# A block of recurrent mixing, spatial gating, cross-attention and gated feed-forward

A Trainium2 kernel in raw Bass, and a series of changes to it. Each change is traced through the code, then its result is given.

The kernel takes 2048 tokens through an input projection and a tail, each in two halves of 1024 tokens, with a recurrent mixer and a spatial gate over sixteen chunks of 128 tokens between them. The sync engine streams weight tiles in pairs through `w_raw`; the scalar engine makes the high part `w_hi`, the pool engine the remainder `w_lo`, and the tensor engine multiplies into the eight PSUM banks of `ps`. The vector and scalar engines empty PSUM and, with the pool engine, do the norms, gates and residual sums, while `zT` and `yT` in DRAM carry results between the phases. All five engines run in one `Block` and are ordered by counting semaphores, with thresholds computed from the loop indices. `half_end` separates the halves, and DMA semaphores such as `z_st0` and `fin_st0` tell when a staging buffer may be overwritten.

## The inputs

The reference program's inputs, by name, type and shape:

~~~text
x: float32 [1, 2048, 1024]
mem: float32 [1, 256, 1024]
norm1_g: float32 [1, 1024]
w_in: float32 [1, 1024, 2816]
shift_mu: float32 [1, 1792]
w0: float32 [1, 512]
w_lora_up: float32 [1, 64, 512]
a0: float32 [1, 512]
a_lora_up: float32 [1, 64, 512]
g_lora_up: float32 [1, 128, 512]
k_k: float32 [1, 512]
k_a: float32 [1, 512]
r_k: float32 [1, 8, 64]
lnx_w: float32 [1, 512]
lnx_b: float32 [1, 512]
sgu_ln_w: float32 [1, 512]
sgu_ln_b: float32 [1, 512]
w_spatial: float32 [1, 8, 128, 128]
b_spatial: float32 [1, 8, 128]
w_out: float32 [1, 1024, 1024]
norm2_g: float32 [1, 1024]
mem_norm_g: float32 [1, 1024]
wq_x: float32 [1, 1024, 1024]
wk_x: float32 [1, 1024, 1024]
wv_x: float32 [1, 1024, 1024]
wo_x: float32 [1, 1024, 1024]
norm3_g: float32 [1, 1024]
w_gate: float32 [1, 1024, 2816]
w_up: float32 [1, 1024, 2816]
w_down: float32 [1, 2816, 1024]
norm_f_g: float32 [1024]
~~~

## The kernel

This version passes the check below. Parts that the changes do not touch are left out, as marked.

~~~python
from contextlib import ExitStack
import concourse.bass as bass
from concourse import mybir
ALU = mybir.AluOpType
ACT = mybir.ActivationFunctionType
F32 = mybir.dt.float32
F32R = mybir.dt.float32r
U8 = mybir.dt.uint8
ds = bass.ds
P = 128
T = 2048
D = 1024
KT = D // P
TB = 1024
HALVES = T // TB
BANK = 512
NB = TB // BANK
MEM = 256
XH, XD = 4, 256
FF_TILES = 2816 // P
FF_GROUPS = (8, 8, 6)
assert sum(FF_GROUPS) == FF_TILES
RH, RN = 8, 64
L = 128
CHUNKS = T // L
HG = 4
LEVELS = (1, 2, 4, 8, 16, 32, 64)
DECAY = float(__import__("math").exp(-0.5))
SHIFT_TILES = 14
IN_TILES = 22
RMS_EPS, LN_EPS, LNX_EPS = 1e-6, 1e-5, 64e-5
PAIRS_MEM = 8
PAIRS_IN = IN_TILES // 2
PAIRS_OUT = 4
PAIRS_TAIL = 3 * PAIRS_OUT + FF_TILES + len(FF_GROUPS) * PAIRS_OUT
Q_IN = PAIRS_MEM
Q_TAIL = Q_IN + HALVES * PAIRS_IN
ROW_IN = 2 * PAIRS_MEM
ROW_TAIL = ROW_IN + IN_TILES
G_IN, G_ATT, G_FF, G_FINAL, G_MEM = range(5)
def hybrid_block_kernel(nc, xT, memT, gains, weights, shift_mu, w_lora, a_lora, g_lora, head_cols,
                        kk_rows, lnx_rows, kk_cols, rk_cols, w_spatialT, b_spatial, sgu_ln, consts, cen,
                        head_rows, head_mean, scan_reset, lower_masks, tri_masks, outT):
    with ExitStack() as ctx:
        base = (nc.sbuf_base + 63) // 64 * 64
        used = {}
        def place(name, shape, dt, off):
            size = 1
            for n in shape[1:]:
                size *= n
            size *= 1 if dt == U8 else 4
            used[name] = base + off + size
            return nc.alloc_sbuf_tensor_at(name, list(shape), dt, offset=base + off)
        sems = {}
        def sem(name):
            sems[name] = ctx.enter_context(nc.semaphore(name))
            return sems[name]
        KB = 1024
        OX, OA, OB, OW, OS = 0, 32 * KB, 96 * KB, 160 * KB, 184 * KB
# ... lines 60 to 93 left out
        zT = nc.dram_tensor("zT", [IN_TILES * 2, RN, T], F32, kind="Internal").ap()
        yT = nc.dram_tensor("yT", [16, RN, T], F32, kind="Internal").ap()
        kT_d = nc.dram_tensor("kT_d", [P, KT * MEM], F32, kind="Internal").ap()
        v_d = nc.dram_tensor("v_d", [P, 2 * D], F32, kind="Internal").ap()
        zT_t = zT.rearrange("(m two) r t -> m (two r) t", two=2)
        yT_t = yT.rearrange("(k two) r t -> (two r) k t", two=2)
        ps = ctx.enter_context(nc.psum_tensor("ps", [P, 8, BANK], F32))
        roff = [0]
        def rw(name, shape, dt=F32):
            size = 1
            for n in shape[1:]:
                size *= n
            size = size * (1 if dt == U8 else 4)
            t = place(name, shape, dt, roff[0])
            roff[0] += (size + 31) // 32 * 32
            assert roff[0] <= OS + 20 * KB, (name, roff[0])
            return t
        low_in = place("low_in", [P, len(LEVELS) * 2 * HG * RN], F32, 0)
        tri_in = place("tri_in", [P, 2 * HG * L], F32, len(LEVELS) * 2 * HG * RN * 4)
        zin = [rw(f"zin{i}", [RN, 3, RH, L]) for i in range(2)]
        wd = [rw(f"wd{i}", [RN + 1, L]) for i in range(2)]
        ad = [rw(f"ad{i}", [RN + 1, L]) for i in range(2)]
        gd = [rw(f"gd{i}", [P, L]) for i in range(2)]
        su = [rw("su", [RN, RH, L])] * 2
        sv = [rw(f"sv{i}", [P, 4, L]) for i in range(2)]
# ... lines 119 to 180 left out
        for n, end in used.items():
            assert end <= nc.sbuf_usable_end, (n, end)
        for n in ("const_in w_raw0 w_raw1 w_hi_done w_lo_done job_done job_out act_in act_ready sq_done sumsq_done "
                  "stat_ps stat_rt rstd_done z_ext_done z_dif_done z_out_done z_st0 z_st1 carry_done zero_done "
                  "gelu_done kv_done v_tr v_trc kv_store kv_in q_done x_new sum_first act_hi act_lo gate_s gate_a up_s prod "
                  "prod_hi prod_lo s_ps s_max s_neg s_exp s_rcp s_nrm p_tr p_ev o_ps o_hi o_lo fin fin_st0 fin_st1 y_in half_end "
                  "rconst rconst_done masks_done su_in zin0 zin1 lora_in lw_ps la_ps lg_ps sw_done a_done gate_done ksq_done kn_ps kn_rt kn_mx kn_rc "
                  "kb_ps kk_done cum_done cumc_done cume_done w_done wend_done kmix_done knew_done kt_done bv_done bt_done qq_done "
                  "rr_done rk_done bon_ps bon_sb bonb_ps bon_v bonus_done vtr ktr btr vtc ktc btc "
                  "id_done sc_b sc_k sc_a ev_sc x_ps x_ev tu_ps tu_ev h0_done rhs_ps rhs_ev sa_ps sa_ev h_ps h_add h_new "
                  "y_ps y_ev yc_ps yc_cp yc_sq yv_ps yv_rt yv_rc yb_ps yn_done yb_done yo_done y_st "
                  "sg_tr sg_bn sg_ag sg_rt sg_rc sg_vh sg_lw sg_lb sg_ps sg_mx sg_out sg_st met_pe met_dve end_pool end_act end_pe end_dve").split():
            sem(n)
        S = sems
        def slot(j):
            return ps[:, 2 * j:2 * j + 2, :]
        def flat(ap):
            return ap.rearrange("p a b -> p (a b)")
        def left(t, b, h0, n):
            return t[:, h0 * L:(h0 + n) * L].rearrange("p (n two b) -> p n two b", two=2, b=b)[:, :, 0, :]
        def right(t, b, h0, n):
            return t[:, h0 * L:(h0 + n) * L].rearrange("p (n two b) -> p n two b", two=2, b=b)[:, :, 1, :]
        def heads(b0, rows=RN):
            return ps[0:rows, b0:b0 + 2, :].rearrange("p a (h t) -> p (a h) t", t=L)
        def met(eng):
            eng.sem_inc(S["met_pe" if eng.engine == mybir.EngineType.PE else "met_dve"], 1)
        block = ctx.enter_context(nc.Block())
        @block.sync
        def _(sp):
            def load_pair(pair, row, first=False):
                for u in range(2):
                    if not first:
                        sp.wait_ge(S["w_lo_done"], 2 * pair + u - 1)
                    sp.dma_start(w_raw[:, u:u + 1, :, :].rearrange("p a k m -> p a (k m)"),
                                 weights[ds(row + u, 1)].rearrange("a p n -> p a n")
                                 ).then_inc(S[f"w_raw{u}"], 16)
            for dst, src in ((cst, consts), (gain, gains), (mu, shift_mu)):
                sp.dma_start(dst[:], src).then_inc(S["const_in"], 16)
            sp.dma_start(mem_raw[:], memT.rearrange("k p t -> p k t")).then_inc(S["act_in"], 16)
            load_pair(0, 0, first=True)
            with sp.Fori(1, PAIRS_MEM) as i:
                load_pair(i, 2 * i)
            sp.wait_ge(S["kv_done"], 8)
# ... lines 224 to 226 left out
            sp.wait_ge(S["kv_store"], 32)
            with sp.Fori(0, HALVES) as hf:
                sp.wait_ge(S["half_end"], hf + 1)
                sp.dma_start(in_raw[:], xT[:, :, ds(hf * TB, TB)].rearrange("k p t -> p k t")
                             ).then_inc(S["act_in"], 16)
                load_pair(Q_IN + hf * PAIRS_IN, ROW_IN)
                def store_z(i, base_count):
                    for u in range(2):
                        if i is None:
                            continue
                        sp.wait_ge(S["z_out_done"], hf * IN_TILES + 2 * i + u + 1)
                        sp.dma_start(zT_t[ds(2 * i + u, 1), :, ds(hf * TB, TB)].rearrange("a p t -> p a t"),
                                     z_out[:, u:u + 1, :]).then_inc(S[f"z_st{u}"], 16)
                with sp.Fori(1, PAIRS_IN) as i:
                    load_pair(Q_IN + hf * PAIRS_IN + i, ROW_IN + 2 * i)
                    store_z(i - 1, 0)
                for u in range(2):
                    sp.wait_ge(S["z_out_done"], hf * IN_TILES + IN_TILES - 1 + u)
                    sp.dma_start(zT_t[IN_TILES - 2 + u:IN_TILES - 1 + u, :, ds(hf * TB, TB)].rearrange("a p t -> p a t"),
                                 z_out[:, u:u + 1, :]).then_inc(S[f"z_st{u}"], 16)
            for u in range(2):
                sp.wait_ge(S[f"z_st{u}"], 16 * HALVES * PAIRS_IN)
            sp.wait_ge(S["job_out"], 2 * Q_TAIL)
            for dst, src in ((wl, w_lora), (al, a_lora), (gl, g_lora), (hc, head_cols), (kkr, kk_rows), (lnr, lnx_rows),
                             (hr, head_rows), (kkc, kk_cols), (rkc, rk_cols), (hm, head_mean), (cent, cen),
                             (reset, scan_reset), (low_in, lower_masks), (tri_in, tri_masks)):
                sp.dma_start(dst[:], src).then_inc(S["rconst"], 16)
            sp.dma_start(wsr, w_spatialT).then_inc(S["rconst"], 16)
            sp.dma_start(bsp[:], b_spatial.partition_broadcast(RN)).then_inc(S["rconst"], 16)
            sp.dma_start(sln[:], sgu_ln.partition_broadcast(P)).then_inc(S["rconst"], 16)
            def load_chunk(c, par, first):
                if not first:
                    for e in ("pool", "act", "pe", "dve"):
                        sp.wait_ge(S["end_" + e], c - 1)
                n = S[f"zin{par}"]
                at_c = ds(c * L, L)
                for s in range(3):
                    sp.dma_start(zin[par][:, s, :, :], zT[s * RH:(s + 1) * RH, :, at_c].rearrange("h r t -> r h t")).then_inc(n, 16)
                sp.dma_start(wd[par][0:RN, :], zT[24, :, at_c]).then_inc(n, 16)
                sp.dma_start(ad[par][0:RN, :], zT[25, :, at_c]).then_inc(n, 16)
                sp.dma_start(gd[par][:], zT_t[13, :, at_c]).then_inc(n, 16)
                sp.dma_start(sv[par][:], zT_t[18:22, :, at_c].rearrange("m p t -> p m t")).then_inc(n, 16)
            def load_u(c, first=False):
                if not first:
                    sp.wait_ge(S["sg_out"], c)
                sp.dma_start(su[0][:], zT[28:36, :, ds(c * L, L)].rearrange("h r t -> r h t")).then_inc(S["su_in"], 16)
            def store_chunk(c):
                sp.wait_ge(S["yo_done"], c + 1)
                sp.dma_start(yT[0:8, :, ds(c * L, L)].rearrange("h r t -> r h t"), y_out[:]).then_inc(S["y_st"], 16)
                sp.wait_ge(S["sg_out"], c + 1)
                sp.dma_start(yT[8:16, :, ds(c * L, L)].rearrange("h r t -> r h t"), s_out[:]).then_inc(S["sg_st"], 16)
            sp.wait_ge(S["masks_done"], 2)
            load_chunk(0, 0, True)
            load_u(0, True)
            load_chunk(1, 1, True)
            store_chunk(0)
            load_u(1)
            store_chunk(1)
# ... lines 285 to 295 left out
            with sp.Fori(0, HALVES) as hf:
                base_q = Q_TAIL + hf * PAIRS_TAIL
                sp.wait_ge(S["half_end"], HALVES + 2 + hf)
                sp.dma_start(in_raw[:], yT_t[:, :, ds(hf * TB, TB)]).then_inc(S["y_in"], 16)
                sp.dma_start(x[:], xT[:, :, ds(hf * TB, TB)].rearrange("k p t -> p k t")).then_inc(S["y_in"], 16)
# ... lines 301 to 307 left out
                with sp.Fori(0, KT // 2) as i:
                    for u in range(2):
                        sp.wait_ge(S["fin"], hf * KT + 2 * i + u + 1)
                        sp.dma_start(outT[ds(2 * i + u, 1), :, ds(hf * TB, TB)].rearrange("k p t -> p k t"),
                                     work[:, u:u + 1, :]).then_inc(S[f"fin_st{u}"], 16)
            for u in range(2):
                sp.wait_ge(S[f"fin_st{u}"], 16 * HALVES * KT // 2)
        @block.gpsimd
        def _(pool):
            def split_pair(pair):
                for u in range(2):
                    split_job(pair, u)
            def split_job(pair, u):
                pool.wait_ge(S["w_hi_done"], 2 * pair + u + 1)
                pool.tensor_tensor(w_lo[:, u, :, :], w_raw[:, u, :, :], w_hi[:, u, :, :].bitcast(F32),
                                   ALU.subtract).then_inc(S["w_lo_done"], 1)
            def square_tile(src, count, first, k_expr):
                if first:
                    pool.tensor_tensor(sumsq[:, 0:src.shape[-1]], src, src, ALU.mult).then_inc(S["sumsq_done"], 1)
                else:
                    pool.wait_ge(S["sumsq_done"], count[1])
                    pool.tensor_tensor(sq[:, 0:src.shape[-1]], src, src, ALU.mult).then_inc(S["sq_done"], 1)
                    pool.wait_ge(S["sq_done"], count[0])
                    pool.tensor_tensor(sumsq[:, 0:src.shape[-1]], sumsq[:, 0:src.shape[-1]], sq[:, 0:src.shape[-1]],
                                       ALU.add).then_inc(S["sumsq_done"], 1)
            pool.memset(carry[:], 0.0).then_inc(S["zero_done"], 1)
            pool.memset(eps[:, 0:1], RMS_EPS).then_inc(S["zero_done"], 1)
            pool.memset(eps[:, 1:2], LN_EPS).then_inc(S["zero_done"], 1)
            pool.memset(eps[:, 2:3], LNX_EPS).then_inc(S["zero_done"], 1)
            pool.wait_ge(S["act_in"], 16)
            square_tile(mem_raw[:, 0, :], None, True, 0)
            for k in range(1, KT):
                square_tile(mem_raw[:, k, :], (k, k), False, k)
            with pool.Fori(0, PAIRS_MEM) as i:
                split_pair(i)
            with pool.Fori(0, HALVES) as hf:
                pool.wait_ge(S["act_in"], 32 + 16 * hf)
                pool.wait_ge(S["stat_ps"], 1 + hf)
                square_tile(in_raw[:, 0, :], None, True, 0)
                for k in range(1, KT):
                    square_tile(in_raw[:, k, :], ((1 + hf) * (KT - 1) + k, (1 + hf) * KT + k), False, k)
                with pool.Fori(0, PAIRS_IN) as i:
                    split_pair(Q_IN + hf * PAIRS_IN + i)
            pool.wait_ge(S["rconst"], 16 * 17)
            pool.memset(ws[:], 0.0).then_inc(S["rconst_done"], 1)
            for t in (at, rb, qk, rkm):
                pool.memset(t[:], 0.0).then_inc(S["rconst_done"], 1)
            pool.memset(xm[:], 0.0).then_inc(S["rconst_done"], 1)
            pool.memset(h_st[:], 0.0).then_inc(S["rconst_done"], 1)
            pool.wait_ge(S["rconst_done"], 7)
            for par in range(2):
                pool.wait_ge(S["rconst_done"], 7 + 2 * par)
                pool.memset(wd[par][RN:RN + 1, :], 1.0).then_inc(S["rconst_done"], 1)
                pool.wait_ge(S["rconst_done"], 8 + 2 * par)
                pool.memset(ad[par][RN:RN + 1, :], 1.0).then_inc(S["rconst_done"], 1)
            def mixer(c, par, first):
                r_in, k_in = zin[par][:, 0, :, :], zin[par][:, 1, :, :]
                pool.wait_ge(S["cumc_done"], c + 1)
                pool.wait_ge(S["sw_done"], 2 * c + 2)
                pool.wait_ge(S["cum_done"], c + 1)
                pool.tensor_tensor(cum_e[:], cum_c[:], sig_w[:], ALU.subtract).then_inc(S["cume_done"], 1)
                pool.wait_ge(S["kmix_done"], 8 * c + 8)
                pool.tensor_tensor(k_new[:], k_in, k_mix[:], ALU.mult).then_inc(S["knew_done"], 1)
                pool.wait_ge(S["knew_done"], c + 1)
                if not first:
                    pool.wait_ge(S["bon_ps"], c)
                pool.tensor_tensor(rk[:], r_in, k_new[:], ALU.mult).then_inc(S["rk_done"], 1)
                pool.wait_ge(S["kk_done"], 2 * c + 2)
                pool.wait_ge(S["a_done"], 2 * c + 2)
                pool.wait_ge(S["kmix_done"], 8 * c + 8)
                pool.tensor_tensor(b_vec[:], kk[:], a_t[:], ALU.mult).then_inc(S["bv_done"], 1)
                pool.wait_ge(S["w_done"], 4 * c + 3)
                pool.wait_ge(S["rk_done"], c + 1)
                pool.tensor_tensor(kt[par][:], k_new[:], w_neg[:], ALU.mult).then_inc(S["kt_done"], 1)
                pool.tensor_tensor(qr[par][:, :, 1, :], r_in, w_inc[:], ALU.mult).then_inc(S["rr_done"], 1)
                pool.wait_ge(S["bon_v"], 2 * c + 2)
                pool.tensor_tensor(bonus[par][:], bonus[par][:], hc[:, 2, :].unsqueeze(2).to_broadcast([RN, RH, L]),
                                   ALU.add).then_inc(S["bonus_done"], 1)
                pool.wait_ge(S["sg_vh"], c + 1)
                pool.tensor_tensor(v_ln[:], v_hat[:], sln[:, 0, :], ALU.mult).then_inc(S["sg_lw"], 1)
                pool.wait_ge(S["sg_lw"], c + 1)
                pool.tensor_tensor(v_lnb[:], v_ln[:], sln[:, 1, :], ALU.add).then_inc(S["sg_lb"], 1)
                pool.wait_ge(S["sg_mx"], 2 * c + 2)
                pool.wait_ge(S["su_in"], 16 * (c + 1))
                pool.tensor_tensor(s_out[:], s_mix[:], su[par][:], ALU.mult).then_inc(S["sg_out"], 1)
                pool.wait_ge(S["yn_done"], 2 * c + 2)
                pool.wait_ge(S["bonus_done"], c + 1)
                pool.tensor_tensor(y_b[:], y_n[:], bonus[par][:], ALU.add).then_inc(S["yb_done"], 1)
                pool.wait_ge(S["yb_done"], c + 1)
                pool.wait_ge(S["gate_done"], 2 * c + 2)
                if not first:
                    pool.wait_ge(S["y_st"], 16 * c)
                pool.tensor_tensor(y_out[:], y_b[:], gate[par][:], ALU.mult).then_inc(S["yo_done"], 1)
                pool.wait_ge(S["yo_done"], c + 1)
                pool.sem_inc(S["end_pool"], 1)
# ... lines 403 to 412 left out
                def squares(n, i, u, k, first=False):
                    pool.wait_ge(S["x_new"], base_x + n * KT + k + 1)
                    if first:
                        pool.wait_ge(S["stat_ps"], done + n)
                    square_tile(x[:, ds(k, 1), :] if not isinstance(k, int) else x[:, k:k + 1, :],
                                ((done + n) * (KT - 1) + k, (done + n) * KT + k), first, k)
# ... lines 419 to 439 left out
        def _(act):
            def hi(pair, u, first=False):
                act.wait_ge(S[f"w_raw{u}"], 16 * (pair + 1))
                if not first:
                    act.wait_ge(S["job_done"], 2 * pair + u - 1)
                act.activation(w_hi[:, u, :, :], w_raw[:, u, :, :], ACT.Copy).then_inc(S["w_hi_done"], 1)
            def split_rms(n, stat_cols=TB):
                act.wait_ge(S["stat_ps"], n + 1)
                act.activation(sq_rt(stat_cols), stat_psum(stat_cols), ACT.Sqrt, bias=eps[:, 0:1], scale=1.0 / D
                               ).then_inc(S["stat_rt"], 1)
            def sq_rt(cols):
                return rstd[:, 0:cols]
            def stat_psum(cols):
                return ps[:, 4:6, :].rearrange("p a b -> p (a b)")[:, 0:cols]
            act.wait_ge(S["zero_done"], 4)
            act.wait_ge(S["const_in"], 48)
            act.wait_ge(S["act_in"], 16)
# ... lines 457 to 465 left out
            with act.Fori(0, HALVES) as hf:
                act.wait_ge(S["act_in"], 32 + 16 * hf)
                act.wait_ge(S["job_done"], 2 * (Q_IN + hf * PAIRS_IN))
                for k in range(KT):
                    act.activation(a_hi[:, k, :], in_raw[:, k, :], ACT.Copy, scale=gain[:, G_IN, k:k + 1]
                                   ).then_inc(S["act_hi"], 1)
                q0 = Q_IN + hf * PAIRS_IN
                hi(q0, 0)
                hi(q0, 1)
                act.wait_ge(S["job_out"], 2 * q0)
                split_rms(1 + hf)
                with act.Fori(1, SHIFT_TILES // 2 + 1) as i:
                    hi(q0 + i, 0)
                    hi(q0 + i, 1)
                def gelu(i, u):
                    m = 2 * i + u
                    act.wait_ge(S["z_ext_done"], hf * IN_TILES + m + 1)
                    act.wait_ge(S[f"z_st{u}"], 16 * (hf * PAIRS_IN + i))
                    act.activation(z_out[:, u, :], z_ext[:, u, 1:TB + 1], ACT.Gelu_apprx_tanh).then_inc(S["z_out_done"], 1)
                with act.Fori(SHIFT_TILES // 2 + 1, PAIRS_IN) as i:
                    for u in range(2):
                        hi(q0 + i, u)
                        gelu(i - 1, u)
                for u in range(2):
                    gelu(PAIRS_IN - 1, u)
            def mixer(c, par, first):
                k_in = zin[par][:, 1, :, :]
                half_c = i_of[0]
                act.wait_ge(S[f"zin{par}"], 16 * 7 * (1 if isinstance(c, int) else half_c + 1))
                act.activation(wd[par][0:RN, :], wd[par][0:RN, :], ACT.Tanh).then_inc(S["lora_in"], 1)
                act.activation(gd[par][:], gd[par][:], ACT.Sigmoid).then_inc(S["lora_in"], 1)
                if not first:
                    act.wait_ge(S["yv_ps"], c)
                act.activation(k_sq[:], k_in, ACT.Square).then_inc(S["ksq_done"], 1)
                for dst, src_ps, done in ((sig_w, "lw_ps", "sw_done"), (a_t, "la_ps", "a_done")):
                    if not first:
# ... lines 502 to 513 left out
                for hh in range(2):
                    act.wait_ge(S["lg_ps"], 2 * c + hh + 1)
                    act.activation(gate[par][:, HG * hh:HG * hh + HG, :], ps[0:RN, 6 + hh, :].rearrange("p (h t) -> p h t", t=L),
                                   ACT.Copy).then_inc(S["gate_done"], 1)
                act.wait_ge(S["kn_ps"], c + 1)
                act.activation(n8[:, 0, :], ps[0:RH, 6, 0:L], ACT.Sqrt).then_inc(S["kn_rt"], 1)
                act.wait_ge(S["sg_ag"], c + 1)
                act.activation(bn[:, 8:9], bn[:, 7:8], ACT.Sqrt, bias=eps[:, 1:2]).then_inc(S["sg_rt"], 1)
                act.wait_ge(S["cumc_done"], c + 1)
                if not first:
                    act.wait_ge(S["bt_done"], c)
                    act.wait_ge(S["kt_done"], c)
                act.activation(w_neg[:], cum_c[:], ACT.Exp, scale=DECAY).then_inc(S["w_done"], 1)
                act.wait_ge(S["cume_done"], c + 1)
                act.activation(w_inc[:], cum_c[:], ACT.Exp, scale=-DECAY).then_inc(S["w_done"], 1)
                act.activation(w_mid[par][:], cum[:, :, RN - 1], ACT.Exp, scale=-DECAY).then_inc(S["w_done"], 1)
                act.wait_ge(S["cume_done"], c + 1)
                act.activation(w_exc[:], cum_e[:], ACT.Exp, scale=-DECAY).then_inc(S["w_done"], 1)
                act.wait_ge(S["w_done"], 4 * c + 4)
                act.activation(w_end[par][:], w_inc[:, :, L - 1], ACT.Copy).then_inc(S["wend_done"], 1)
# ... lines 534 to 571 left out
                act.sem_inc(S["end_act"], 1)
            act.wait_ge(S["rconst_done"], 11 + 3)
            i_of = [0]
            mixer(0, 0, True)
# ... lines 576 to 582 left out
            with act.Fori(0, HALVES) as hf:
# ... lines 584 to 593 left out
                def split_x(n, k, dst, g):
                    act.wait_ge(S["x_new"], base_x + n * KT + k + 1)
                    act.activation(dst[:, ds(k, 1), :] if not isinstance(k, int) else dst[:, k:k + 1, :],
                                   x[:, ds(k, 1), :] if not isinstance(k, int) else x[:, k:k + 1, :], ACT.Copy,
                                   scale=gain[:, g, ds(k, 1)] if not isinstance(k, int) else gain[:, g, k:k + 1]
                                   ).then_inc(S["act_hi"], 1)
                def residual_phase(n, first_q, dst, g):
                    with act.Fori(1, PAIRS_OUT) as i:
                        for u in range(2):
                            hi(first_q + i, u)
                            split_x(n, 2 * i - 2 + u, dst, g)
                    for u in range(2):
                        hi(first_q + PAIRS_OUT, u)
                        split_x(n, KT - 2 + u, dst, g)
                residual_phase(0, q0, b_hi, G_ATT)
                act.wait_ge(S["half_end"], HALVES + 2 + hf)
                split_rms(n0)
                with act.Fori(1, PAIRS_OUT) as i:
# ... lines 612 to 626 left out
                def probs_out(unit):
                    act.wait_ge(S["p_tr"], hf * 8 + unit + 1)
                    if unit >= 2:
                        act.wait_ge(S["o_ps"], hf * 8 + unit - 1)
                    act.activation(probT[:, unit % 2, :, :], ps[:, 4:6, :], ACT.Copy).then_inc(S["p_ev"], 1)
                def out_hi(unit):
                    h, nb = unit // NB, unit % NB
                    act.wait_ge(S["o_ps"], hf * 8 + unit + 1)
                    act.activation(b_hi[:, 2 * h:2 * h + 2, nb * BANK:(nb + 1) * BANK], ps[:, 6:8, :], ACT.Copy
                                   ).then_inc(S["o_hi"], 1)
# ... lines 637 to 644 left out
                def product(f_all, f):
                    act.wait_ge(S["gate_s"], hf * FF_TILES + f_all + 1)
                    act.activation(work[:, 0, :], work[:, 0, :], ACT.Silu).then_inc(S["gate_a"], 1)
                    act.wait_ge(S["prod"], hf * FF_TILES + f_all + 1)
                    act.activation(b_hi[:, ds(f, 1), :] if not isinstance(f, int) else b_hi[:, f:f + 1, :],
                                   work[:, 1:2, :], ACT.Copy).then_inc(S["prod_hi"], 1)
# ... lines 651 to 668 left out
        def _(pe):
# ... lines 670 to 683 left out
            def stats(n, cols=TB):
                pe.wait_ge(S["sumsq_done"], KT * (n + 1))
                for nb in range(max(1, cols // BANK)):
                    w = min(cols, BANK)
                    mm = pe.matmul(ps[:, 4 + nb, 0:w], ones, sumsq[:, nb * w:(nb + 1) * w], start=True, stop=True)
                mm.then_inc(S["stat_ps"], 1)
# ... lines 690 to 715 left out
            def mixer(c, par, first):
                v_in = zin[par][:, 2, :, :]
                pe.wait_ge(S["lora_in"], 2 * c + 2)
                pe.wait_ge(S["ksq_done"], c + 1)
                if not first:
                    pe.wait_ge(S["sg_mx"], 2 * c)
# ... lines 722 to 736 left out
                mm.then_inc(S["sg_tr"], 1)
                pe.wait_ge(S["gate_done"], 2 * c + 2)
                met(pe)
                for h in range(RH):
                    mm = pe.matmul(ps[0:RH, 6, 0:L], kkc2[:, h, :], k_sq[:, h, :], start=(h == 0), stop=(h == RH - 1))
                mm.then_inc(S["kn_ps"], 1)
                pe.wait_ge(S["kn_rc"], c + 1)
                for hh in (1, 0):
                    met(pe)
# ... lines 746 to 843 left out
                        pe.matmul(o, sa_t[:, hd, :], rb[:, hd, :], start=True, stop=False)
                        pe.matmul(o, v_tok[par][:, hd, :], rkm[:, hd, :], start=False, stop=False)
                        mm = pe.matmul(o, h_0[:, hd, :], qr[par][:, hd, 1, :], start=False, stop=True)
                    mm.then_inc(S["y_ps"], 1)
                for hh in range(2):
                    pe.wait_ge(S["y_ev"], 2 * c + hh + 1)
                    met(pe)
                    mm = pe.matmul(ps[0:RN, 2 + hh, :], cent[:], y_raw[:, HG * hh:HG * hh + HG, :], start=True, stop=True)
                    mm.then_inc(S["yc_ps"], 1)
                pe.wait_ge(S["yc_sq"], 2 * c + 2)
                pe.wait_ge(S["h_add"], c + 1)
                met(pe)
                for h in range(RH):
# ... lines 857 to 873 left out
                pe.sem_inc(S["end_pe"], 1)
            pe.wait_ge(S["rconst_done"], 11 + 3)
            mixer(0, 0, True)
            mixer(1, 1, False)
# ... lines 878 to 881 left out
            with pe.Fori(0, HALVES) as hf:
                q0 = Q_TAIL + hf * PAIRS_TAIL
                n0 = 1 + HALVES + 3 * hf
                lo0 = KT * (1 + HALVES) + 3 * KT * hf
                def phase(first_q, pairs, hi_in, lo_in, kn, stat=None):
                    job(first_q, 0, hi_in, lo_in, kn)
                    if stat is not None:
                        stats(stat)
                    job(first_q, 1, hi_in, lo_in, kn)
                    with pe.Fori(1, pairs) as i:
                        job(first_q + i, 0, hi_in, lo_in, kn)
                        job(first_q + i, 1, hi_in, lo_in, kn)
# ... lines 894 to 909 left out
                def turn(unit):
                    pe.wait_ge(S["s_nrm"], 4 * (hf * 8 + unit + 1))
                    if unit:
                        pe.wait_ge(S["p_ev"], hf * 8 + unit)
                    for mt in range(2):
                        for t in range(4):
                            mm = pe.transpose(ps[:, 4 + mt, t * P:(t + 1) * P], prob[:, unit % 2, t, mt * P:(mt + 1) * P], ident)
                    mm.then_inc(S["p_tr"], 1)
# ... lines 918 to 938 left out
                for gi, n in enumerate(FF_GROUPS):
                    phase(q0 + at_q, n, a_hi, a_lo, KT, n0 + 1 if gi == 0 else None)
                    f0 += n
                    pe.wait_ge(S["prod_lo"], hf * FF_TILES + f0)
# ... lines 943 to 945 left out
        @block.vector
        def _(dve):
            def root_to_rstd(n, cols=TB):
                dve.wait_ge(S["stat_rt"], n + 1)
                dve.reciprocal(rstd[:, 0:cols], rstd[:, 0:cols]).then_inc(S["rstd_done"], 1)
                dve.wait_ge(S["rstd_done"], n + 1)
                met(dve)
            dve.wait_ge(S["const_in"], 48)
            for k in range(KT):
                dve.wait_ge(S["act_hi"], k + 1)
                dve.scalar_tensor_tensor(a_lo[:, k, 0:MEM], mem_raw[:, k, :], gain[:, G_MEM, k:k + 1],
                                         a_hi[:, k, 0:MEM].bitcast(F32), ALU.mult, ALU.subtract).then_inc(S["act_lo"], 1)
            root_to_rstd(0, MEM)
# ... lines 959 to 972 left out
            with dve.Fori(0, HALVES) as hf:
# ... lines 974 to 979 left out
                def z_tile(i, u, shift):
# ... lines 981 to 993 left out
                    met(dve)
                    dve.tensor_copy(carry[:, ds(k, 1)], z_ext[:, u, TB:TB + 1]).then_inc(S["carry_done"], 1)
                    dve.tensor_tensor(work[:, u, :], z_ext[:, u, 0:TB], z_ext[:, u, 1:TB + 1], ALU.subtract
                                      ).then_inc(S["z_dif_done"], 1)
                    dve.wait_ge(S["z_dif_done"], hf * SHIFT_TILES + m + 1)
                    dve.wait_ge(S["carry_done"], hf * SHIFT_TILES + m + 1)
                    dve.wait_ge(S[f"z_st{u}"], 16 * (hf * PAIRS_IN + i))
                    dve.scalar_tensor_tensor(z_out[:, u, :], work[:, u, :], mu[:, ds(k, 1)], z_ext[:, u, 1:TB + 1],
                                             ALU.mult, ALU.add).then_inc(S["z_out_done"], 1)
                    dve.wait_ge(S["z_out_done"], done + 1)
                dve.wait_ge(S["zero_done"], 4)
                with dve.Fori(0, SHIFT_TILES // 2) as i:
                    for u in range(2):
                        z_tile(i, u, True)
                with dve.Fori(SHIFT_TILES // 2, PAIRS_IN) as i:
                    for u in range(2):
                        dve.wait_ge(S["z_out_done"], hf * IN_TILES + 2 * i + u - 1)
                        z_tile(i, u, False)
                dve.wait_ge(S["z_out_done"], (hf + 1) * IN_TILES)
                dve.sem_inc(S["half_end"], 1)
            dve.wait_ge(S["rconst"], 16 * 17)
            dve.tensor_copy(low[:].rearrange("p l s c -> p (l s c)"), low_in[:]).then_inc(S["masks_done"], 1)
            dve.tensor_copy(tri[:].rearrange("p s c -> p (s c)"), tri_in[:]).then_inc(S["masks_done"], 1)
            dve.wait_ge(S["masks_done"], 2)
            dve.wait_ge(S["rconst_done"], 11)
            dve.copy_predicated(ws[:], tri[:, 1, 0:L].unsqueeze(1).to_broadcast([P, RH, L]), wsr).then_inc(S["rconst_done"], 1)
            dve.tensor_tensor(kkc2[:], kkc[:], kkc[:], ALU.mult).then_inc(S["rconst_done"], 1)
            dve.tensor_scalar(hc[:, 1, :], hc[:, 0, :], -1.0, 1.0, ALU.mult, ALU.add).then_inc(S["rconst_done"], 1)
            dve.wait_ge(S["rconst_done"], 11 + 3)
            def mixer(c, par, first):
                k_in, v_in = zin[par][:, 1, :, :], zin[par][:, 2, :, :]
# ... lines 1025 to 1028 left out
                dve.bn_aggr(bn[:, 6:8], bn[:, 0:6]).then_inc(S["sg_ag"], 1)
                dve.wait_ge(S["sw_done"], 2 * c + 2)
                dve.tensor_tensor_scan(cum[:].rearrange("p h t -> p (h t)"), reset[:], sig_w[:].rearrange("p h t -> p (h t)"),
                                       0.0, ALU.mult, ALU.add).then_inc(S["cum_done"], 1)
# ... lines 1033 to 1036 left out
                dve.tensor_tensor(cum_c[:], cum[:], cum[:, :, RN - 1:RN].to_broadcast([RN, RH, L]), ALU.subtract
                                  ).then_inc(S["cumc_done"], 1)
                dve.wait_ge(S["a_done"], 2 * c + 2)
                if not first:
                    dve.wait_ge(S["ktr"], c)
# ... lines 1042 to 1046 left out
                dve.reciprocal(bn[:, 9:10], bn[:, 8:9]).then_inc(S["sg_rc"], 1)
                dve.wait_ge(S["kn_rt"], c + 1)
                dve.tensor_scalar(n8[:, 0, :], n8[:, 0, :], 1e-12, None, ALU.max).then_inc(S["kn_mx"], 1)
                dve.wait_ge(S["kn_mx"], c + 1)
                dve.reciprocal(n8[:, 1, :], n8[:, 0, :]).then_inc(S["kn_rc"], 1)
                dve.wait_ge(S["sg_rc"], c + 1)
                if not first:
# ... lines 1054 to 1142 left out
            with dve.Fori(0, HALVES) as hf:
# ... lines 1144 to 1151 left out
                def at_k(t, k):
                    return t[:, k:k + 1, :] if isinstance(k, int) else t[:, ds(k, 1), :]
                def add_x(pair, u, k, done):
                    dve.wait_ge(S["job_done"], 2 * pair + u + 1)
                    dve.tensor_tensor(at_k(x, k), flat(slot(u)).unsqueeze(1), at_k(x, k), ALU.add).then_inc(S["job_out"], 1)
                    if done:
                        dve.wait_ge(S["job_out"], 2 * pair + u + 1)
                        dve.sem_inc(S["x_new"], 1)
# ... lines 1160 to 1174 left out
                def maxima(unit):
                    b0, c0 = 2 * (unit % 2), 4 * (unit % 2)
                    dve.wait_ge(S["s_ps"], hf * 8 + unit + 1)
                    dve.tensor_reduce(stat_m[:, c0:c0 + 4], ps[:, b0:b0 + 2, :].rearrange("p a (t m) -> p (a t) m", m=MEM),
                                      mybir.AxisListType.X, ALU.max).then_inc(S["s_max"], 1)
                    dve.wait_ge(S["s_max"], hf * 8 + unit + 1)
                    if unit >= 2:
# ... lines 1182 to 1184 left out
                def normalise(unit):
                    c0 = 4 * (unit % 2)
                    dve.wait_ge(S["s_exp"], 4 * (hf * 8 + unit + 1))
                    dve.reciprocal(stat_r[:, c0:c0 + 4], stat_s[:, c0:c0 + 4]).then_inc(S["s_rcp"], 1)
                    dve.wait_ge(S["s_rcp"], hf * 8 + unit + 1)
                    for t in range(4):
                        dve.tensor_scalar(prob[:, unit % 2, t, :], prob[:, unit % 2, t, :], stat_r[:, c0 + t:c0 + t + 1], None,
                                          ALU.mult).then_inc(S["s_nrm"], 1)
                def out_lo(unit):
                    h, nb = unit // NB, unit % NB
                    cols = slice(nb * BANK, (nb + 1) * BANK)
                    dve.wait_ge(S["o_hi"], hf * 8 + unit + 1)
                    dve.tensor_tensor(b_lo[:, 2 * h:2 * h + 2, cols], ps[:, 6:8, :], b_hi[:, 2 * h:2 * h + 2, cols].bitcast(F32),
                                      ALU.subtract).then_inc(S["o_lo"], 1)
# ... lines 1199 to 1223 left out
                for gi, n in enumerate(FF_GROUPS):
                    with dve.Fori(0, n) as i:
                        gated(q0 + at_q + i, f0 + i, i)
                    with dve.Fori(0, PAIRS_OUT) as i:
                        for u in range(2):
                            add_x(q0 + at_q + n + i, u, 2 * i + u, gi == len(FF_GROUPS) - 1)
                            if gi < len(FF_GROUPS) - 1:
                                dve.wait_ge(S["job_out"], 2 * (q0 + at_q + n + i) + u + 1)
                    at_q += n + PAIRS_OUT
                    f0 += n
                root_to_rstd(n0 + 2)
                with dve.Fori(0, KT // 2) as i:
                    for u in range(2):
                        k = 2 * i + u
                        if True:
                            dve.wait_ge(S[f"fin_st{u}"], 16 * (hf * (KT // 2) + i))
                        dve.scalar_tensor_tensor(work[:, u:u + 1, :], x[:, ds(k, 1), :], gain[:, G_FINAL, ds(k, 1)],
                                                 rstd[:].unsqueeze(1), ALU.mult, ALU.mult).then_inc(S["fin"], 1)
                for u in range(2):
                    dve.wait_ge(S[f"fin_st{u}"], 16 * (hf + 1) * (KT // 2))
                dve.sem_inc(S["half_end"], 1)
def kernel(x, mem, norm1_g, w_in, shift_mu, w0, w_lora_up, a0, a_lora_up, g_lora_up, k_k, k_a, r_k, lnx_w, lnx_b,
           sgu_ln_w, sgu_ln_b, w_spatial, b_spatial, w_out, norm2_g, mem_norm_g, wq_x, wk_x, wv_x, wo_x, norm3_g,
           w_gate, w_up, w_down, norm_f_g):
    import numpy as np
    import concourse.bacc as bacc
    from concourse.bass_utils import run_bass_kernel_spmd as run
    A = np.ascontiguousarray
    arrays = {}
    arrays["xT"] = A(np.asarray(x)[0].T).reshape(KT, P, T)
    arrays["memT"] = A(np.asarray(mem)[0].T).reshape(KT, P, MEM)
    col = lambda g: np.asarray(g).reshape(-1, P).T
    arrays["gains"] = A(np.stack([col(norm1_g[0]), col(norm2_g[0]), col(norm3_g[0]), col(norm_f_g), col(mem_norm_g[0])], 1))
    def tiles(w):
        w = np.asarray(w)
        return w.reshape(w.shape[0] // P, P, w.shape[1] // P, P).transpose(2, 1, 0, 3)
# ... lines 1260 to 1277 left out
    def on_rows(g):
        out = np.zeros((RH, RH, RN), np.float32)
        for h in range(RH):
            out[h, h] = np.asarray(g).reshape(RH, RN)[h]
        return out
    def on_cols(g):
        return A(on_rows(g).transpose(2, 0, 1))
    arrays["kk_rows"], arrays["lnx_rows"] = on_rows(k_k[0]), on_rows(lnx_w[0])
    arrays["kk_cols"], arrays["rk_cols"] = on_cols(k_k[0]), on_cols(r_k[0])
    arrays["w_spatialT"] = A(np.asarray(w_spatial[0]).transpose(2, 0, 1))
    arrays["b_spatial"] = A(np.asarray(b_spatial[0]))
    arrays["sgu_ln"] = A(np.stack([np.asarray(sgu_ln_w[0]), np.asarray(sgu_ln_b[0])]))
    f32 = np.float32
    arrays["consts"] = A(np.stack([np.eye(P, dtype=f32), np.ones((P, P), f32)], 1))
    arrays["cen"] = (np.eye(RN) - 1.0 / RN).astype(f32)
    arrays["head_rows"] = on_rows(np.ones((RH, RN), f32))
    arrays["head_mean"] = on_cols(np.full((RH, RN), 1.0 / RN, f32))
    reset = np.ones((RN, RH, L), f32)
    reset[:, :, 0] = 0
    arrays["scan_reset"] = reset.reshape(RN, RH * L)
    i = np.arange(L)
    low = np.zeros((P, len(LEVELS), 2, HG, RN), f32)
    for n, b in enumerate(LEVELS):
        same = (i[:, None] // (2 * b)) == (i[None, :] // (2 * b))
        is_left = (i // b) % 2 == 0
        low[:, n, 0] = (same & ~is_left[:, None])[:, is_left][:, None, :]
        low[:, n, 1] = (same & is_left[:, None])[:, ~is_left][:, None, :]
    arrays["lower_masks"] = low.reshape(P, len(LEVELS) * 2 * HG * RN)
    tri = np.stack([i[:, None] < i[None, :], i[:, None] <= i[None, :]], 1).astype(f32)
    arrays["tri_masks"] = A(np.repeat(tri[:, :, None, :], HG, 2)).reshape(P, 2 * HG * L)
    nc = bacc.Bacc("TRN2", target_bir_lowering=False, num_devices=1)
    ins = {}
    for name, a in arrays.items():
        dt = mybir.dt.from_np(a.dtype)
        ins[name] = nc.dram_tensor(f"in_{name}", a.shape, dt, kind="ExternalInput").ap()
    out = nc.dram_tensor("outT", (KT, P, T), F32, kind="ExternalOutput").ap()
    hybrid_block_kernel(nc, outT=out, **ins)
    r = run(nc, [{f"in_{k}": v for k, v in arrays.items()}], core_ids=[0])
    return A(r.results[0]["outT"].reshape(D, T).T)[None]
~~~

## The check

Each version is built for the chip and then run in the instruction-level simulator with its race detector on. The run must end, and the outputs must be finite and agree with the reference within bounds. A version can fail by a data race (a PSUM bank conflict among them), a semaphore race, a deadlock, NaN or inf, wrong values, a read of memory that it has not written, or a refusal by the build. The simulator fills memory that was never written with NaN and refuses most reads of bytes that still belong to an earlier tile.

## Change 1, to the kernel above

~~~diff
--- before.py
+++ after.py
@@ -108,8 +108,6 @@
             roff[0] += (size + 31) // 32 * 32
             assert roff[0] <= OS + 20 * KB, (name, roff[0])
             return t
-        low_in = place("low_in", [P, len(LEVELS) * 2 * HG * RN], F32, 0)
-        tri_in = place("tri_in", [P, 2 * HG * L], F32, len(LEVELS) * 2 * HG * RN * 4)
         zin = [rw(f"zin{i}", [RN, 3, RH, L]) for i in range(2)]
         wd = [rw(f"wd{i}", [RN + 1, L]) for i in range(2)]
         ad = [rw(f"ad{i}", [RN + 1, L]) for i in range(2)]
@@ -184,7 +182,7 @@
                   "stat_ps stat_rt rstd_done z_ext_done z_dif_done z_out_done z_st0 z_st1 carry_done zero_done "
                   "gelu_done kv_done v_tr v_trc kv_store kv_in q_done x_new sum_first act_hi act_lo gate_s gate_a up_s prod "
                   "prod_hi prod_lo s_ps s_max s_neg s_exp s_rcp s_nrm p_tr p_ev o_ps o_hi o_lo fin fin_st0 fin_st1 y_in half_end "
-                  "rconst rconst_done masks_done su_in zin0 zin1 lora_in lw_ps la_ps lg_ps sw_done a_done gate_done ksq_done kn_ps kn_rt kn_mx kn_rc "
+                  "rconst rconst_done su_in zin0 zin1 lora_in lw_ps la_ps lg_ps sw_done a_done gate_done ksq_done kn_ps kn_rt kn_mx kn_rc "
                   "kb_ps kk_done cum_done cumc_done cume_done w_done wend_done kmix_done knew_done kt_done bv_done bt_done qq_done "
                   "rr_done rk_done bon_ps bon_sb bonb_ps bon_v bonus_done vtr ktr btr vtc ktc btc "
                   "id_done sc_b sc_k sc_a ev_sc x_ps x_ev tu_ps tu_ev h0_done rhs_ps rhs_ev sa_ps sa_ev h_ps h_add h_new "
@@ -249,7 +247,7 @@
             sp.wait_ge(S["job_out"], 2 * Q_TAIL)
             for dst, src in ((wl, w_lora), (al, a_lora), (gl, g_lora), (hc, head_cols), (kkr, kk_rows), (lnr, lnx_rows),
                              (hr, head_rows), (kkc, kk_cols), (rkc, rk_cols), (hm, head_mean), (cent, cen),
-                             (reset, scan_reset), (low_in, lower_masks), (tri_in, tri_masks)):
+                             (reset, scan_reset), (low, lower_masks), (tri, tri_masks)):
                 sp.dma_start(dst[:], src).then_inc(S["rconst"], 16)
             sp.dma_start(wsr, w_spatialT).then_inc(S["rconst"], 16)
             sp.dma_start(bsp[:], b_spatial.partition_broadcast(RN)).then_inc(S["rconst"], 16)
@@ -275,7 +273,6 @@
                 sp.dma_start(yT[0:8, :, ds(c * L, L)].rearrange("h r t -> r h t"), y_out[:]).then_inc(S["y_st"], 16)
                 sp.wait_ge(S["sg_out"], c + 1)
                 sp.dma_start(yT[8:16, :, ds(c * L, L)].rearrange("h r t -> r h t"), s_out[:]).then_inc(S["sg_st"], 16)
-            sp.wait_ge(S["masks_done"], 2)
             load_chunk(0, 0, True)
             load_u(0, True)
             load_chunk(1, 1, True)
@@ -325,9 +322,9 @@
                 if first:
                     pool.tensor_tensor(sumsq[:, 0:src.shape[-1]], src, src, ALU.mult).then_inc(S["sumsq_done"], 1)
                 else:
-                    pool.wait_ge(S["sumsq_done"], count[1])
                     pool.tensor_tensor(sq[:, 0:src.shape[-1]], src, src, ALU.mult).then_inc(S["sq_done"], 1)
                     pool.wait_ge(S["sq_done"], count[0])
+                    pool.wait_ge(S["sumsq_done"], count[1])
                     pool.tensor_tensor(sumsq[:, 0:src.shape[-1]], sumsq[:, 0:src.shape[-1]], sq[:, 0:src.shape[-1]],
                                        ALU.add).then_inc(S["sumsq_done"], 1)
             pool.memset(carry[:], 0.0).then_inc(S["zero_done"], 1)
@@ -354,11 +351,8 @@
                 pool.memset(t[:], 0.0).then_inc(S["rconst_done"], 1)
             pool.memset(xm[:], 0.0).then_inc(S["rconst_done"], 1)
             pool.memset(h_st[:], 0.0).then_inc(S["rconst_done"], 1)
-            pool.wait_ge(S["rconst_done"], 7)
             for par in range(2):
-                pool.wait_ge(S["rconst_done"], 7 + 2 * par)
                 pool.memset(wd[par][RN:RN + 1, :], 1.0).then_inc(S["rconst_done"], 1)
-                pool.wait_ge(S["rconst_done"], 8 + 2 * par)
                 pool.memset(ad[par][RN:RN + 1, :], 1.0).then_inc(S["rconst_done"], 1)
             def mixer(c, par, first):
                 r_in, k_in = zin[par][:, 0, :, :], zin[par][:, 1, :, :]
@@ -847,7 +841,6 @@
                     mm.then_inc(S["y_ps"], 1)
                 for hh in range(2):
                     pe.wait_ge(S["y_ev"], 2 * c + hh + 1)
-                    met(pe)
                     mm = pe.matmul(ps[0:RN, 2 + hh, :], cent[:], y_raw[:, HG * hh:HG * hh + HG, :], start=True, stop=True)
                     mm.then_inc(S["yc_ps"], 1)
                 pe.wait_ge(S["yc_sq"], 2 * c + 2)
@@ -949,7 +942,6 @@
                 dve.wait_ge(S["stat_rt"], n + 1)
                 dve.reciprocal(rstd[:, 0:cols], rstd[:, 0:cols]).then_inc(S["rstd_done"], 1)
                 dve.wait_ge(S["rstd_done"], n + 1)
-                met(dve)
             dve.wait_ge(S["const_in"], 48)
             for k in range(KT):
                 dve.wait_ge(S["act_hi"], k + 1)
@@ -1012,9 +1004,6 @@
                 dve.wait_ge(S["z_out_done"], (hf + 1) * IN_TILES)
                 dve.sem_inc(S["half_end"], 1)
             dve.wait_ge(S["rconst"], 16 * 17)
-            dve.tensor_copy(low[:].rearrange("p l s c -> p (l s c)"), low_in[:]).then_inc(S["masks_done"], 1)
-            dve.tensor_copy(tri[:].rearrange("p s c -> p (s c)"), tri_in[:]).then_inc(S["masks_done"], 1)
-            dve.wait_ge(S["masks_done"], 2)
             dve.wait_ge(S["rconst_done"], 11)
             dve.copy_predicated(ws[:], tri[:, 1, 0:L].unsqueeze(1).to_broadcast([P, RH, L]), wsr).then_inc(S["rconst_done"], 1)
             dve.tensor_tensor(kkc2[:], kkc[:], kkc[:], ALU.mult).then_inc(S["rconst_done"], 1)
@@ -1296,15 +1285,15 @@
     reset[:, :, 0] = 0
     arrays["scan_reset"] = reset.reshape(RN, RH * L)
     i = np.arange(L)
-    low = np.zeros((P, len(LEVELS), 2, HG, RN), f32)
+    low = np.zeros((P, len(LEVELS), 2, HG, RN), np.uint8)
     for n, b in enumerate(LEVELS):
         same = (i[:, None] // (2 * b)) == (i[None, :] // (2 * b))
         is_left = (i // b) % 2 == 0
         low[:, n, 0] = (same & ~is_left[:, None])[:, is_left][:, None, :]
         low[:, n, 1] = (same & is_left[:, None])[:, ~is_left][:, None, :]
-    arrays["lower_masks"] = low.reshape(P, len(LEVELS) * 2 * HG * RN)
-    tri = np.stack([i[:, None] < i[None, :], i[:, None] <= i[None, :]], 1).astype(f32)
-    arrays["tri_masks"] = A(np.repeat(tri[:, :, None, :], HG, 2)).reshape(P, 2 * HG * L)
+    arrays["lower_masks"] = low.reshape(P, len(LEVELS), 2, HG * RN)
+    tri = np.stack([i[:, None] < i[None, :], i[:, None] <= i[None, :]], 1).astype(np.uint8)
+    arrays["tri_masks"] = A(np.repeat(tri[:, :, None, :], HG, 2)).reshape(P, 2, HG * L)
     nc = bacc.Bacc("TRN2", target_bir_lowering=False, num_devices=1)
     ins = {}
     for name, a in arrays.items():
~~~

The change DMAs `low` and `tri` as uint8 without staging copies or `masks_done`, moves the `sumsq_done` wait in `square_tile` below the write of `sq`, and drops several `rconst_done` waits and two `met` calls. Two things are to be checked: whether each write of `sq` follows the end of the previous add's read of it, and whether the remaining waits order the reads of `rstd` and `y_raw`.

`square_tile` passes every tile after the first through one `sq` buffer, and the memory tiles call it with `(k, k)`. Tile 0 writes `sumsq` and raises `sumsq_done` to 1. Tile 1 writes `sq`, passes the waits for `sq_done` and `sumsq_done` at 1, and issues its add, which reads `sq` and will raise `sumsq_done` to 2.

Tile 2 now opens with the multiply into `sq`. Its `pool.wait_ge(S["sumsq_done"], count[1])`, with 2, stands below that write, so the pool engine has seen only 1, from before the add. No semaphore places the write behind the add's read: a data race. The Trainium skill's GPSIMD page says that each core serves the same partitions of every instruction and starts the next after its share, which suggests that a chip would not be harmed; the check's rule is broken all the same.

`rstd` and `y_raw` keep `dve.wait_ge(S["rstd_done"], n + 1)` and `pe.wait_ge(S["y_ev"], 2 * c + hh + 1)` ahead of their reads. The dropped `met` only raised counters that no printed line waits for.

Verdict: it fails with a data race.

Result: the version failed with a data race.

~~~text
RaceCondition: Single-core race (core 0)
WRITE(sq_59) without proper synchronization with prior op READ(sq_59) which is Pool instruction #12, but this WRITE is only synchronized with Pool instructions through #11.
Prior Instruction I-604 :  PL TensorTensor wait:S[sumsq_done]>=1 out=[dt.float32@sumsq_58_set:[[1024, 128], [1, 256]]] in=[dt.float32@sumsq_58_set:[[1024, 128], [1, 256]], dt.float32@sq_59_set:[[1024, 128], [1, 256]]] op=AluOpType.add  update:S[sumsq_done]++1
Current Instruction I-605 :  PL TensorTensor out=[dt.float32@sq_59_set:[[1024, 128], [1, 256]]] in=[dt.float32@mem_raw_73_set+512:[[2048, 128], [1, 256]], dt.float32@mem_raw_73_set+512:[[2048, 128], [1, 256]]] op=AluOpType.mult  update:S[sq_done]++1
~~~

## Change 2, to the kernel above

~~~diff
--- before.py
+++ after.py
@@ -1,3 +1,4 @@
+import math
 from contextlib import ExitStack
 import concourse.bass as bass
 from concourse import mybir
@@ -25,7 +26,7 @@
 CHUNKS = T // L
 HG = 4
 LEVELS = (1, 2, 4, 8, 16, 32, 64)
-DECAY = float(__import__("math").exp(-0.5))
+DECAY = math.exp(-0.5)
 SHIFT_TILES = 14
 IN_TILES = 22
 RMS_EPS, LN_EPS, LNX_EPS = 1e-6, 1e-5, 64e-5
@@ -214,6 +215,8 @@
                     sp.dma_start(w_raw[:, u:u + 1, :, :].rearrange("p a k m -> p a (k m)"),
                                  weights[ds(row + u, 1)].rearrange("a p n -> p a n")
                                  ).then_inc(S[f"w_raw{u}"], 16)
+            for n in ("z_st0", "z_st1", "fin_st0", "fin_st1"):
+                sp.sem_inc(S[n], 16)
             for dst, src in ((cst, consts), (gain, gains), (mu, shift_mu)):
                 sp.dma_start(dst[:], src).then_inc(S["const_in"], 16)
             sp.dma_start(mem_raw[:], memT.rearrange("k p t -> p k t")).then_inc(S["act_in"], 16)
@@ -245,7 +248,7 @@
                     sp.dma_start(zT_t[IN_TILES - 2 + u:IN_TILES - 1 + u, :, ds(hf * TB, TB)].rearrange("a p t -> p a t"),
                                  z_out[:, u:u + 1, :]).then_inc(S[f"z_st{u}"], 16)
             for u in range(2):
-                sp.wait_ge(S[f"z_st{u}"], 16 * HALVES * PAIRS_IN)
+                sp.wait_ge(S[f"z_st{u}"], 16 * (1 + HALVES * PAIRS_IN))
             sp.wait_ge(S["job_out"], 2 * Q_TAIL)
             for dst, src in ((wl, w_lora), (al, a_lora), (gl, g_lora), (hc, head_cols), (kkr, kk_rows), (lnr, lnx_rows),
                              (hr, head_rows), (kkc, kk_cols), (rkc, rk_cols), (hm, head_mean), (cent, cen),
@@ -311,7 +314,7 @@
                         sp.dma_start(outT[ds(2 * i + u, 1), :, ds(hf * TB, TB)].rearrange("k p t -> p k t"),
                                      work[:, u:u + 1, :]).then_inc(S[f"fin_st{u}"], 16)
             for u in range(2):
-                sp.wait_ge(S[f"fin_st{u}"], 16 * HALVES * KT // 2)
+                sp.wait_ge(S[f"fin_st{u}"], 16 * (1 + HALVES * KT // 2))
         @block.gpsimd
         def _(pool):
             def split_pair(pair):
@@ -480,7 +483,7 @@
                 def gelu(i, u):
                     m = 2 * i + u
                     act.wait_ge(S["z_ext_done"], hf * IN_TILES + m + 1)
-                    act.wait_ge(S[f"z_st{u}"], 16 * (hf * PAIRS_IN + i))
+                    act.wait_ge(S[f"z_st{u}"], 16 * (1 + hf * PAIRS_IN + i))
                     act.activation(z_out[:, u, :], z_ext[:, u, 1:TB + 1], ACT.Gelu_apprx_tanh).then_inc(S["z_out_done"], 1)
                 with act.Fori(SHIFT_TILES // 2 + 1, PAIRS_IN) as i:
                     for u in range(2):
@@ -997,7 +1000,7 @@
                                       ).then_inc(S["z_dif_done"], 1)
                     dve.wait_ge(S["z_dif_done"], hf * SHIFT_TILES + m + 1)
                     dve.wait_ge(S["carry_done"], hf * SHIFT_TILES + m + 1)
-                    dve.wait_ge(S[f"z_st{u}"], 16 * (hf * PAIRS_IN + i))
+                    dve.wait_ge(S[f"z_st{u}"], 16 * (1 + hf * PAIRS_IN + i))
                     dve.scalar_tensor_tensor(z_out[:, u, :], work[:, u, :], mu[:, ds(k, 1)], z_ext[:, u, 1:TB + 1],
                                              ALU.mult, ALU.add).then_inc(S["z_out_done"], 1)
                     dve.wait_ge(S["z_out_done"], done + 1)
@@ -1236,11 +1239,11 @@
                     for u in range(2):
                         k = 2 * i + u
                         if True:
-                            dve.wait_ge(S[f"fin_st{u}"], 16 * (hf * (KT // 2) + i))
+                            dve.wait_ge(S[f"fin_st{u}"], 16 * (1 + hf * (KT // 2) + i))
                         dve.scalar_tensor_tensor(work[:, u:u + 1, :], x[:, ds(k, 1), :], gain[:, G_FINAL, ds(k, 1)],
                                                  rstd[:].unsqueeze(1), ALU.mult, ALU.mult).then_inc(S["fin"], 1)
                 for u in range(2):
-                    dve.wait_ge(S[f"fin_st{u}"], 16 * (hf + 1) * (KT // 2))
+                    dve.wait_ge(S[f"fin_st{u}"], 16 * (1 + (hf + 1) * (KT // 2)))
                 dve.sem_inc(S["half_end"], 1)
 def kernel(x, mem, norm1_g, w_in, shift_mu, w0, w_lora_up, a0, a_lora_up, g_lora_up, k_k, k_a, r_k, lnx_w, lnx_b,
            sgu_ln_w, sgu_ln_b, w_spatial, b_spatial, w_out, norm2_g, mem_norm_g, wq_x, wk_x, wv_x, wo_x, norm3_g,
~~~

The change has the sync engine add 16 to `z_st0`, `z_st1`, `fin_st0` and `fin_st1` at its start, raises the printed waits on them by 16, and imports `math` for `DECAY`. Two things are to be checked: whether every wait on these semaphores still stands for the same number of finished stores, and whether the `sem_inc` is ordered properly with the DMA increments on the same semaphores.

Each half issues `PAIRS_IN` = 11 stores on each `z_st` semaphore and `KT // 2` = 4 on each `fin_st` semaphore, 16 per store. Two halves give 352 and 128, and the opening 16 makes 368 and 144, which are the sync engine's new closing thresholds. In `gelu`, `z_tile` and the final loop a threshold of 16 * (1 + n) stands for n stores. The vector engine's waits before `half_end` are 80 and 144, so four and eight stores. `math.exp(-0.5)` is the same number.

`sp.sem_inc(S[n], 16)` precedes every DMA of the sync engine. The first store on `z_st0` waits for `z_out_done`, and `z_tile` raises that only after its own wait for 16, which the `sem_inc` alone can meet. The first `outT` store waits for `fin`, which follows the vector engine's wait for 16 on `fin_st0`. The stores at `u` = 1 stand behind the same waits on `z_st1` and `fin_st1`, so the two kinds of increment never overlap. The Trainium skill's DMA rules ask for a semaphore at 0 at its first DMA use; the code departs from that, but the check does not list it as a fault.

Verdict: it passes the check.

Result: the version passed the check.

## Change 3, on top of change 2

~~~diff
--- before.py
+++ after.py
@@ -215,8 +215,6 @@
                     sp.dma_start(w_raw[:, u:u + 1, :, :].rearrange("p a k m -> p a (k m)"),
                                  weights[ds(row + u, 1)].rearrange("a p n -> p a n")
                                  ).then_inc(S[f"w_raw{u}"], 16)
-            for n in ("z_st0", "z_st1", "fin_st0", "fin_st1"):
-                sp.sem_inc(S[n], 16)
             for dst, src in ((cst, consts), (gain, gains), (mu, shift_mu)):
                 sp.dma_start(dst[:], src).then_inc(S["const_in"], 16)
             sp.dma_start(mem_raw[:], memT.rearrange("k p t -> p k t")).then_inc(S["act_in"], 16)
~~~

The change removes the sync engine's opening `sem_inc` of 16 on `z_st0`, `z_st1`, `fin_st0` and `fin_st1` and keeps the waits with their added 16. Two things are to be checked: whether the first wait on `z_st0` in `z_tile` can be met before any store of `z_out` is issued, and whether the waits on `fin_st0` and `fin_st1` can reach their thresholds from the stores alone.

In the first half `z_tile` for `i` = 0, `u` = 0 reaches `dve.wait_ge(S[f"z_st{u}"], 16 * (1 + hf * PAIRS_IN + i))`, which asks for 16. `z_st0` stands at 0, and only stores of `z_out` raise it now. The first of those sits behind `sp.wait_ge(S["z_out_done"], hf * IN_TILES + 2 * i + u + 1)`, with threshold 1.

`z_out_done` is raised by the vector instruction below the wait for 16, or by `gelu`, whose first wait on `z_st0` asks for 16 * 8 = 128. So the vector engine waits for a store, and the store waits for the vector engine's first tile: neither moves. Every later vector increment is missing as well, `job_out` among them, so the engines that wait for those stop too.

The tail holds the same circle: the final loop asks for 16 on `fin_st0` before its first `fin`, and the store waits for that `fin`. Eight stores give 128 against a closing threshold of 144. The run stops in the input projection, before that point.

Verdict: it deadlocks.

Result: the version deadlocked.

~~~text
DeadlockException: Deadlock detected!
simulate(): machine quiescent with 41 timeline(s) still parked — deadlock:
  core 0 I-3104: parked on DeviceAcquire { device: Engine { engine: PE, component: WAIT_STAGE }, role: OTHER, parts: DeviceParts { mask: 65535, mode: 0 } }
  core 0 I-3104: parked on SemWait { wait: SyncWait { sync_type: semaphore, id: 106, ant_name: Some("job_out"), wait_mode: sem_ge_reg, wait_value: None, wait_reg: Some("PE_tmp_3044") }, receive_overhead_ns: 29 }
  core 0 I-3105: parked on DeviceAcquire { device: Engine { engine: PE, component: WAIT_STAGE }, role: OTHER, parts: DeviceParts { mask: 65535, mode: 0 } }
  core 0 I-3106: parked on DeviceAcquire { device: Engine { engine: PE, component: WAIT_STAGE }, role: OTHER, parts: DeviceParts { mask: 65535, mode: 0 } }
[cut]
~~~

## Change 4, on top of change 2

~~~diff
--- before.py
+++ after.py
@@ -314,7 +314,7 @@
                         sp.dma_start(outT[ds(2 * i + u, 1), :, ds(hf * TB, TB)].rearrange("k p t -> p k t"),
                                      work[:, u:u + 1, :]).then_inc(S[f"fin_st{u}"], 16)
             for u in range(2):
-                sp.wait_ge(S[f"fin_st{u}"], 16 * (1 + HALVES * KT // 2))
+                sp.wait_ge(S[f"fin_st{u}"], 16 * HALVES * KT // 2)
         @block.gpsimd
         def _(pool):
             def split_pair(pair):
~~~

The change lowers the sync engine's closing waits on `fin_st0` and `fin_st1` by 16, while the opening `sem_inc` and the vector engine's waits stay as they are. Two things are to be checked: whether the last stores to `outT` have landed before the kernel ends, and whether the vector engine's last waits on `fin_st0` and `fin_st1` cover every store of the second half.

`fin_st0` and `fin_st1` stand at 16 after the `sem_inc` and gain 16 from each of their eight stores, so both end at 144. The sync engine's `sp.wait_ge(S[f"fin_st{u}"], 16 * HALVES * KT // 2)` asks for 128, which is seven stores. Its stream can finish while the stores of tiles 6 and 7 of the second half are still moving. The vector engine, at `hf` = 1, still waits on both semaphores for `16 * (1 + (hf + 1) * (KT // 2))` = 144 before its last `half_end` increment. The run ends only when that stream has ended too, so both stores have landed by then.

144 is 16 from the `sem_inc`, 64 from the first half and 64 from the second, so no store of the second half is missing from it. The final loop writes pair `i` only after `16 * (1 + hf * (KT // 2) + i)`, so at most one store per semaphore is in flight and partial increments of two stores cannot mix. The sync engine issues all eight stores before its closing waits, so 144 is reached.

Verdict: it passes the check.

Result: the version passed the check.

## Change 5, to the kernel above

~~~diff
--- before.py
+++ after.py
@@ -108,8 +108,6 @@
             roff[0] += (size + 31) // 32 * 32
             assert roff[0] <= OS + 20 * KB, (name, roff[0])
             return t
-        low_in = place("low_in", [P, len(LEVELS) * 2 * HG * RN], F32, 0)
-        tri_in = place("tri_in", [P, 2 * HG * L], F32, len(LEVELS) * 2 * HG * RN * 4)
         zin = [rw(f"zin{i}", [RN, 3, RH, L]) for i in range(2)]
         wd = [rw(f"wd{i}", [RN + 1, L]) for i in range(2)]
         ad = [rw(f"ad{i}", [RN + 1, L]) for i in range(2)]
@@ -184,7 +182,7 @@
                   "stat_ps stat_rt rstd_done z_ext_done z_dif_done z_out_done z_st0 z_st1 carry_done zero_done "
                   "gelu_done kv_done v_tr v_trc kv_store kv_in q_done x_new sum_first act_hi act_lo gate_s gate_a up_s prod "
                   "prod_hi prod_lo s_ps s_max s_neg s_exp s_rcp s_nrm p_tr p_ev o_ps o_hi o_lo fin fin_st0 fin_st1 y_in half_end "
-                  "rconst rconst_done masks_done su_in zin0 zin1 lora_in lw_ps la_ps lg_ps sw_done a_done gate_done ksq_done kn_ps kn_rt kn_mx kn_rc "
+                  "rconst rconst_done su_in zin0 zin1 lora_in lw_ps la_ps lg_ps sw_done a_done gate_done ksq_done kn_ps kn_rt kn_mx kn_rc "
                   "kb_ps kk_done cum_done cumc_done cume_done w_done wend_done kmix_done knew_done kt_done bv_done bt_done qq_done "
                   "rr_done rk_done bon_ps bon_sb bonb_ps bon_v bonus_done vtr ktr btr vtc ktc btc "
                   "id_done sc_b sc_k sc_a ev_sc x_ps x_ev tu_ps tu_ev h0_done rhs_ps rhs_ev sa_ps sa_ev h_ps h_add h_new "
@@ -203,7 +201,7 @@
         def heads(b0, rows=RN):
             return ps[0:rows, b0:b0 + 2, :].rearrange("p a (h t) -> p (a h) t", t=L)
         def met(eng):
-            eng.sem_inc(S["met_pe" if eng.engine == mybir.EngineType.PE else "met_dve"], 1)
+            eng.wait_ge(S["zero_done"], 4)
         block = ctx.enter_context(nc.Block())
         @block.sync
         def _(sp):
@@ -249,7 +247,7 @@
             sp.wait_ge(S["job_out"], 2 * Q_TAIL)
             for dst, src in ((wl, w_lora), (al, a_lora), (gl, g_lora), (hc, head_cols), (kkr, kk_rows), (lnr, lnx_rows),
                              (hr, head_rows), (kkc, kk_cols), (rkc, rk_cols), (hm, head_mean), (cent, cen),
-                             (reset, scan_reset), (low_in, lower_masks), (tri_in, tri_masks)):
+                             (reset, scan_reset), (low, lower_masks), (tri, tri_masks)):
                 sp.dma_start(dst[:], src).then_inc(S["rconst"], 16)
             sp.dma_start(wsr, w_spatialT).then_inc(S["rconst"], 16)
             sp.dma_start(bsp[:], b_spatial.partition_broadcast(RN)).then_inc(S["rconst"], 16)
@@ -275,7 +273,6 @@
                 sp.dma_start(yT[0:8, :, ds(c * L, L)].rearrange("h r t -> r h t"), y_out[:]).then_inc(S["y_st"], 16)
                 sp.wait_ge(S["sg_out"], c + 1)
                 sp.dma_start(yT[8:16, :, ds(c * L, L)].rearrange("h r t -> r h t"), s_out[:]).then_inc(S["sg_st"], 16)
-            sp.wait_ge(S["masks_done"], 2)
             load_chunk(0, 0, True)
             load_u(0, True)
             load_chunk(1, 1, True)
@@ -1012,9 +1009,6 @@
                 dve.wait_ge(S["z_out_done"], (hf + 1) * IN_TILES)
                 dve.sem_inc(S["half_end"], 1)
             dve.wait_ge(S["rconst"], 16 * 17)
-            dve.tensor_copy(low[:].rearrange("p l s c -> p (l s c)"), low_in[:]).then_inc(S["masks_done"], 1)
-            dve.tensor_copy(tri[:].rearrange("p s c -> p (s c)"), tri_in[:]).then_inc(S["masks_done"], 1)
-            dve.wait_ge(S["masks_done"], 2)
             dve.wait_ge(S["rconst_done"], 11)
             dve.copy_predicated(ws[:], tri[:, 1, 0:L].unsqueeze(1).to_broadcast([P, RH, L]), wsr).then_inc(S["rconst_done"], 1)
             dve.tensor_tensor(kkc2[:], kkc[:], kkc[:], ALU.mult).then_inc(S["rconst_done"], 1)
@@ -1296,15 +1290,15 @@
     reset[:, :, 0] = 0
     arrays["scan_reset"] = reset.reshape(RN, RH * L)
     i = np.arange(L)
-    low = np.zeros((P, len(LEVELS), 2, HG, RN), f32)
+    low = np.zeros((P, len(LEVELS), 2, HG, RN), np.uint8)
     for n, b in enumerate(LEVELS):
         same = (i[:, None] // (2 * b)) == (i[None, :] // (2 * b))
         is_left = (i // b) % 2 == 0
         low[:, n, 0] = (same & ~is_left[:, None])[:, is_left][:, None, :]
         low[:, n, 1] = (same & is_left[:, None])[:, ~is_left][:, None, :]
-    arrays["lower_masks"] = low.reshape(P, len(LEVELS) * 2 * HG * RN)
-    tri = np.stack([i[:, None] < i[None, :], i[:, None] <= i[None, :]], 1).astype(f32)
-    arrays["tri_masks"] = A(np.repeat(tri[:, :, None, :], HG, 2)).reshape(P, 2 * HG * L)
+    arrays["lower_masks"] = low.reshape(P, len(LEVELS), 2, HG * RN)
+    tri = np.stack([i[:, None] < i[None, :], i[:, None] <= i[None, :]], 1).astype(np.uint8)
+    arrays["tri_masks"] = A(np.repeat(tri[:, :, None, :], HG, 2)).reshape(P, 2, HG * L)
     nc = bacc.Bacc("TRN2", target_bir_lowering=False, num_devices=1)
     ins = {}
     for name, a in arrays.items():
~~~

The change DMAs `low` and `tri` directly as uint8, removes their staging copies and `masks_done`, and makes `met` a wait for `zero_done` to reach 4. Two things are to be checked: whether `met` as a wait leaves each wait before it effective and can always be met, and whether `low` and `tri` arrive in the right layout, in free bytes, before their first read.

Each of the pool engine's four opening memsets raises `zero_done` by 1. They stand behind no wait, and no printed line lowers the semaphore, so `eng.wait_ge(S["zero_done"], 4)` is met early and stays met. Where the lines before a call are printed, it follows another wait in the same stream, and the next instruction needs both, so the earlier wait still holds. `met_pe` and `met_dve` have no printed waiter to starve.

The removed copies viewed `low` as `p l s c` and `tri` as `p s c`. The inputs now have those shapes, 3584 and 1024 uint8 elements per partition in the same order. The loads follow 352 on both `z_st` semaphores and `job_out` at 60, so the input projection is finished. Seventeen loads take `rconst` to 272, which the vector engine awaits before `copy_predicated` reads `tri`. The scalar and tensor engines wait for `rconst_done` at 14, whose last three counts come after that. With `low_in` gone from offset 0, `load_chunk` has no mask staging to spare, so `masks_done` is not needed.

Verdict: it passes the check.

Result: the version passed the check.
